# A change to a kernel

A Trainium2 kernel in raw Bass. Each change is traced through the code before it is run; then its result is given, and at the end why.

## The inputs

From the reference program:

~~~python
D_MODEL = 1024
BATCH = 1
SEQ = 256
DEPTH = 2
D_MIX = 2 * D_MODEL
SSD_WIDTH = D_MIX // 2
SSD_HEAD_DIM = 64
SSD_HEADS = SSD_WIDTH // SSD_HEAD_DIM
SSD_GROUPS = 2
SSD_STATE = 64
SSD_CONV = 4
SSD_CHUNK = 128
D_XBC = SSD_WIDTH + 2 * SSD_GROUPS * SSD_STATE
D_SSD_IN = SSD_WIDTH + D_XBC + SSD_HEADS
MLSTM_WIDTH = D_MIX // 4
MLSTM_HEAD_DIM = 128
MLSTM_HEADS = MLSTM_WIDTH // MLSTM_HEAD_DIM
MLSTM_CONV = 4
MLSTM_CHUNK = 128
D_MLSTM_IN = 2 * MLSTM_WIDTH + 2 * MLSTM_HEADS
RWKV_WIDTH = D_MIX // 4
RWKV_HEAD_DIM = 64
RWKV_HEADS = RWKV_WIDTH // RWKV_HEAD_DIM
RWKV_DECAY_RANK = 64
RWKV_AAA_RANK = 64
RWKV_GATE_RANK = 128
D_RWKV_IN = 3 * RWKV_WIDTH + RWKV_DECAY_RANK + RWKV_AAA_RANK + RWKV_GATE_RANK
D_IN = D_SSD_IN + D_MLSTM_IN + D_RWKV_IN
D_FF = 2816
FFN_HALF = 0.5
EPS = 1e-6
RWKV_GN_EPS = 64e-5
_first_inputs = first_inputs
_narrow_inputs = first_inputs
DEPTH_2 = 1
ATTN_WIDTH = D_MODEL // 2
CONV_WIDTH = D_MODEL - ATTN_WIDTH
HEAD_DIM = 64
CONV_K = 3
def setup_inputs(seed=0):
    out = dict(first_inputs(seed))
    for name, value in second_inputs(seed + 1).items():
        if name != "x":
            out[name + "_2"] = value
    return out
def setup_inputs(seed=0):
    import zlib
    import numpy as np
    out = dict(_drawn_inputs(seed))
    spreads = {}
    factors = {}
    for name, (base, spread) in spreads.items():
        noise = np.random.default_rng([zlib.crc32(name.encode()), seed]).standard_normal(out[name].shape)
        drawn = base * np.exp(spread * noise) if base else spread * noise
        out[name] = jnp.asarray(drawn.astype(out[name].dtype))
    for name, factor in factors.items():
        out[name] = (out[name] * factor).astype(out[name].dtype)
    return out
~~~

## The kernel

This version passes the check below. Parts that the changes do not touch are left out, as marked.

~~~python
import collections
from contextlib import ExitStack
import numpy as np
import concourse.bass as bass
from concourse import mybir
F32 = mybir.dt.float32
I32 = mybir.dt.int32
F32R = mybir.dt.float32r
ALU = mybir.AluOpType
ACT = mybir.ActivationFunctionType
AX = mybir.AxisListType
T = 256
# ... lines 13 to 26 left out
    at, out = 0, {}
# ... lines 28 to 49 left out
def in2_at(d, j):
    return 2 * IN2_ORDER.index(2 * d + j // 2) + j % 2
# ... lines 52 to 57 left out
def blocks():
    out = []
    def ffn(f, gu, dn, l):
        for j in range(NF):
            out.append((gu, l, ("pair", j)))
            if f < 4 and j in ada_up(f):
                out.append(("w_ada_2", 0, ("two", 6 * f + ada_up(f).index(j))))
        for n in range(KT):
            out.append((dn, l, ("rows", n, 0)))
            out.append((dn, l, ("rows", n, 1)))
# ... lines 68 to 79 left out
class Signal:
    known = False
    def __init__(self, sem):
        self.sem, self.n, self.at = sem, 0, {}
    def up(self, *event):
        self.n += 1
        if event:
            self.at[event] = self.n
        return self.sem, 1
    def on(self, *event):
        return self.sem, self.at[event] if Signal.known else 1
    def last(self):
        return self.sem, self.n
    def clear(self):
        self.n, self.at = 0, {}
class Blank:
    def wait_ge(self, sem, n):
        return self
    def then_inc(self, sem, n):
        return self
    def matmul(self, *a, **k):
        return self
    def transpose(self, *a, **k):
        return self
    def activation(self, *a, **k):
        return self
    def tensor_tensor(self, *a, **k):
        return self
    def tensor_scalar(self, *a, **k):
        return self
    def scalar_tensor_tensor(self, *a, **k):
        return self
# ... lines 112 to 125 left out
        self.do, self.passed = engine, {}
    def wait_ge(self, sem, n):
        if n > self.passed.get(id(sem), 0):
            self.passed[id(sem)] = n
            self.do.wait_ge(sem, n)
# ... lines 131 to 133 left out
        before = len(out)
        for turn in turns:
            s = turn.split()[0]
            if s != turn and not allowed(turn, done):
                continue
            if done[s] < steps[s] and needs(s, done[s], done):
                out.append(s)
                done[s] += 1
        assert len(out) > before, done
    return out
# ... lines 144 to 159 stand in the diff
    for turn in MIXER_ORDER.split():
        name, _, times = turn.partition("*")
        order.extend([name] * int(times or 1))
    assert collections.Counter(order) == steps, (collections.Counter(order), steps)
    return order
def second_order_of(steps):
    attends = [f"att{j}" for j in range(4)]
    turns = ["proj", "conv", "att0", "att1", "proj", "att2", "att3", "norm0", "first", "norm1"]
    def needs(s, k, done):
        if s == "conv":
            return done["proj"] >= min(2 * in2_at(5, k) + 4, steps["proj"])
        if s in attends:
            j = attends.index(s)
            return done["proj"] >= {0: 2 * in2_at(1, j) + 4, 4: 2 * in2_at(2, j) + 6}.get(k, 0)
        if s == "norm1" and k == 0:
            return done["conv"] == steps["conv"] and done["first"] >= 6
        if s == "norm1" and k == 2:
            return done["first"] == steps["first"]
        if s == "norm0" and k == 0:
            return all(done[n] == steps[n] for n in attends)
        if s == "first":
            return done["proj"] == steps["proj"] and done["norm0"] == steps["norm0"]
        return True
    return in_turns(steps, turns, needs)
def hybrid_kernel(nc, xin, wst, lp, sp2, cst, out):
    ctx = ExitStack()
    with ctx:
# ... lines 187 to 199 left out
        r_pe, r_act, r_dve, r_pool = sig("r_pe"), sig("r_act"), sig("r_dve"), sig("r_pool")
        l_pe, l_act, l_dve = ([sig(f"l_{n}{j}") for j in range(4)] for n in ("pe", "act", "dve"))
# ... lines 202 to 212 left out
        banks = ctx.enter_context(nc.psum_tensor("banks", [128, 8, 512], F32))
        bank = [banks[:, i, :] for i in range(8)]
# ... lines 215 to 227 left out
        X = sb("X", [128, KT, T])
# ... lines 229 to 233 left out
        K64 = sb("K64", [128, 10, 64])
# ... lines 235 to 240 left out
        KP = sb("KP", [128, 80])
        with ExitStack() as part_a:
# ... lines 243 to 245 left out
            LATE = sa("LATE", [128, 16 * T])
# ... lines 247 to 249 left out
            YV = sa("YV", [128, 1344])
            GG = sa("GG", [128, 4, T])
            BC = sa("BC", [128, 2, T])
            GAP = sa("GAP", [128, 640])
            XE = sa("XE", [128, 2048])
            BIG = sa("BIG", [128, 16 * T])
# ... lines 256 to 260 left out
            Y = sa("Y", [128, 16, T])
# ... lines 262 to 297 left out
        def lpc(name, i=0, p=slice(0, 128)):
            return LP[p, LC[name] + i:LC[name] + i + 1]
# ... lines 300 to 405 left out
        def dve_rsqrt(e, signal, src, n, scale, bias, at, event, floor=False):
# ... lines 407 to 497 left out
        i64, lt0 = K64[:, 0, :], K64[:, 9, :]
# ... lines 499 to 633 left out
        def act_ffn(e, f):
# ... lines 635 to 681 left out
            for n in range(KT):
                for h in range(2):
                    if h == 1:
                        src = X2 if f == 4 else X
# ... lines 686 to 835 left out
        us, r_, k_, v_ = tiles(0, 14), tiles(0, 4), tiles(4, 4), tiles(8, 4)
        lw, cu, aa, kn = (late(4 * i) for i in range(4))
        p64 = slice(0, 64)
        rate, mst, scl, w0h, a0h, oka, mid, gf1, m2 = (KP[:, a:b] for a, b in (
# ... lines 840 to 980 left out
                    e.do.activation(TT2[:, i % 3, :], tile_bank(i)[:, 0:T], ACT.Tanh, scale=0.5).then_inc(*p_act.up("first", l, i))
# ... lines 982 to 988 left out
            e.do.tensor_tensor(UP[:, i % 3, 1:T + 1], tile_bank(i)[:, 0:T], ACC[:, :], ALU.mult).then_inc(*p_dve.up("first", l, i))
# ... lines 990 to 1060 left out
        up = UP[:, :, :].rearrange("p n t -> p (n t)")
# ... lines 1062 to 1255 left out
            e.do.tensor_tensor(ex, nmm, cum, ALU.subtract).then_inc(*s_dve.up("rows", l))
# ... lines 1257 to 1334 left out
        yv = YV[:, 0:1024].rearrange("p (n t) -> p n t", t=T)
        ST = YV[:, 1024:1280]
# ... lines 1337 to 1384 left out
        def act_rwkv(e, l):
# ... lines 1386 to 1392 left out
            e.do.activation(gl, gl, ACT.Identity, scale=0.5, bias=halves).then_inc(*r_act.up("gl", l))
            e.wait_ge(*r_dve.on("a0h", l))
            for j in range(4):
                e.wait_ge(*r_pe.on("lora", l, j))
                e.do.activation(lw[:, j, :], bank[2 + j][:, 0:T], ACT.Tanh, scale=0.5, bias=w0h[:, j:j + 1]).then_inc(*r_act.up())
                e.do.activation(aa[:, j, :], bank[2 + j][:, T:2 * T], ACT.Tanh, scale=0.5, bias=a0h[:, j:j + 1]).then_inc(*r_act.up("lora", l, j))
                e.wait_ge(*r_act.last())
                e.do.activation(lw[:, j, :], lw[:, j, :], ACT.Identity, scale=0.5 * LOGW, bias=rates).then_inc(*r_act.up("rate", l, j))
            yield
            for j in range(4):
                e.wait_ge(*r_pe.on("g", l, j))
                e.do.activation(GG[:, j, :], bank[2 + j][:, 0:T], ACT.Copy).then_inc(*r_act.up("g", l, j))
            yield
            for j in range(4):
                e.do.activation(sq_[:, j * T:j * T + T], k_[:, j, :], ACT.Square, scale=lpc("kk", j)).then_inc(*r_act.up("sq", l, j))
            e.do.activation(fl(aa), fl(aa), ACT.Identity, scale=0.5, bias=halves).then_inc(*r_act.up("aa", l))
            yield
            for j in range(4):
                e.do.activation(kn[:, j, :], k_[:, j, :], ACT.Copy, scale=lpc("kk", j)).then_inc(*r_act.up("kn", l, j))
            yield
            for j in range(4):
                e.wait_ge(*r_pe.on("keys", l))
                e.wait_ge(*r_act.last())
                e.do.activation(sq_[:, j * T:j * T + T], aa[:, j, :], ACT.Identity, scale=lpc("ka", j), bias=oka[:, j:j + 1]).then_inc(
# ... lines 1417 to 1421 left out
            e.wait_ge(*r_dve.on("scl", l))
            e.do.activation(scl, scl, ACT.Exp).then_inc(*r_act.up("scl", l))
            for j in range(4):
                e.wait_ge(*r_dve.on("lw", l, j))
                e.do.activation(lw[:, j, :], lw[:, j, :], ACT.Exp).then_inc(*r_act.up("lw", l, j))
                e.do.activation(e1[:, j * T:j * T + T], cu[:, j, :], ACT.Exp).then_inc(*r_act.up())
                e.do.activation(cu[:, j, :], cu[:, j, :], ACT.Exp, scale=-1.0).then_inc(*r_act.up("cu", l, j))
# ... lines 1429 to 1431 left out
        def dve_rwkv(e, l):
# ... lines 1433 to 1436 left out
            for j in range(4):
                e.wait_ge(*r_act.on("rate", l, j))
                e.do.tensor_tensor_scan(cu[:, j, :], BEGINS[:, :], lw[:, j, :], 0.0, ALU.mult, ALU.add).then_inc(*r_dve.up("cu", l))
# ... lines 1440 to 1445 left out
            e.do.tensor_copy(rx_.rearrange("p (n d) -> p n d", d=64), rn.unsqueeze(2).to_broadcast([128, 16, 64])).then_inc(*r_dve.up("rx", l))
            yield
            for j in range(4):
                q = sq_[:, j * T:j * T + T]
                e.wait_ge(*r_act.on("key", l, j))
                e.do.tensor_tensor(k_[:, j, :], k_[:, j, :], q, ALU.mult).then_inc(*r_dve.up())
                e.wait_ge(*r_dve.last())
                e.do.scalar_tensor_tensor(q, r_[:, j, :], lpc("rk", j), k_[:, j, :], ALU.mult, ALU.mult).then_inc(*r_dve.up("rk", l))
            yield
            for j in range(4):
                b = bank[2 + j]
                e.wait_ge(*r_pe.on("bx", l, j))
                e.do.tensor_tensor(Y[:, 12 + j, :], b[:, 0:T], v_[:, j, :], ALU.mult).then_inc(*r_dve.up())
                e.do.tensor_tensor(kn[:, j, :], kn[:, j, :], b[:, T:2 * T], ALU.mult).then_inc(*r_dve.up())
                e.wait_ge(*r_dve.last())
                e.do.tensor_tensor(aa[:, j, :], aa[:, j, :], kn[:, j, :], ALU.mult).then_inc(*r_dve.up("aa", l, j))
                yield
            e.do.tensor_tensor(scl3, cu4[:, :, 0:3, 63], cu4[:, :, 0:3, 31], ALU.subtract).then_inc(*r_dve.up())
            e.wait_ge(*r_dve.last())
            e.do.tensor_tensor(scl3, scl3, cu4[:, :, 1:4, 31], ALU.add).then_inc(*r_dve.up("scl", l))
            e.do.tensor_copy(mid4, cu4[:, :, :, 31]).then_inc(*r_dve.up())
            for j in range(4):
                c4 = cu[:, j, :].rearrange("p (c t) -> p c t", c=4)
                if j == 0:
                    e.wait_ge(*r_dve.last())
                e.do.tensor_tensor(c4, c4, mid[:, 4 * j:4 * j + 4].unsqueeze(2).to_broadcast([128, 4, 64]), ALU.subtract).then_inc(*r_dve.up())
                e.wait_ge(*r_dve.last())
                e.do.tensor_tensor(lw[:, j, :], cu[:, j, :], lw[:, j, :], ALU.subtract).then_inc(*r_dve.up("lw", l, j))
            yield
            for j in range(4):
                e.wait_ge(*r_act.on("lw", l, j))
                e.do.tensor_tensor(kn[:, j, :], kn[:, j, :], lw[:, j, :], ALU.mult).then_inc(*r_dve.up("kn lw", l, j))
                e.wait_ge(*r_act.on("cu", l, j))
                e.do.tensor_tensor(aa[:, j, :], aa[:, j, :], cu[:, j, :], ALU.mult).then_inc(*r_dve.up("aa cu", l, j))
                if j != 2:
                    yield
            e.do.tensor_tensor(fl(k_), fl(k_), fl(cu), ALU.mult).then_inc(*r_dve.up("k", l))
            e.do.tensor_tensor(fl(r_), fl(r_), e1, ALU.mult).then_inc(*r_dve.up("r", l))
# ... lines 1484 to 1486 left out
                    for j in range(3)] + [(RW[:, 768:1536], sq2, RW[:, 1536:1728])]
        vkb = LATE[:, 0:2048].rearrange("p (a j n) -> p a j n", a=2, j=4)
        bk2 = BIG[:, 14 * T:16 * T]
        half = (slice(0, 64), slice(64, 128))
        def level(i):
            return K64[:, 1 + i, :].unsqueeze(1).to_broadcast([128, 4, 64])
        def c4(x):
            return x.rearrange("p (c t) -> p c t", c=4)
        eye4 = i64.unsqueeze(1).to_broadcast([128, 4, 64])
# ... lines 1496 to 1658 stand in the diff
            for j in range(4):
                e.wait_ge(*l_act[j].on("y", l))
                e.do.matmul(bank[2 + j][:, 0:T], cen, yv[:, j, :], start=True, stop=True).then_inc(*r_pe.up("cen", l, j))
            yield
            e.wait_ge(*r_dve.on("lw gg", l, 0))
            for j in range(4):
                e.wait_ge(*r_act.on("squares", l, j))
                for c in range(2):
                    o, s = (c * 4 + j) * 2, j * T + c * 128
# ... lines 1668 to 1679 left out
        def act_fin(e, l):
# ... lines 1681 to 1686 left out
            for j in range(4):
                e.wait_ge(*r_dve.on("y", l, j))
                e.do.activation(y_parts(12 + j)[0], Y[:, 12 + j, :], ACT.Copy).then_inc(*r_act.up("yh", l, 12 + j))
            yield
        def dve_fin(e, l):
            for j in range(4):
                e.wait_ge(*r_act.on("squares", l, j))
                e.do.scalar_tensor_tensor(yv[:, j, :], bank[2 + j][:, 0:T], lpc("lw", j), GG[:, j, :], ALU.mult, ALU.mult).then_inc(
# ... lines 1695 to 1700 left out
            e.do.tensor_copy(frx.rearrange("p (n d) -> p n d", d=64), rn.unsqueeze(2).to_broadcast([128, 16, 64])).then_inc(*r_dve.up("heads rx", l))
            yield
            for j in range(4):
                q, o = yv[:, j, :], Y[:, 12 + j, :]
# ... lines 1705 to 1723 left out
        def pe_ssd(e, l):
            b = bank[7]
            if l == 0:
                e.wait_ge(*in_act.on("lt0"))
            e.wait_ge(*p_dve.on("fourth", l, 19))
            e.wait_ge(*f_dve.on("add", 2 * l, 7))
            for g in range(2):
                for c in range(2):
                    s, pg, o = c * 128, slice(64 * g, 64 * g + 64), (2 * c + g) * 128
# ... lines 1733 to 1796 left out
        def act_ssd(e, l):
            b = bank[7]
            e.wait_ge(*d_pe.on("cb", l))
            e.wait_ge(*p_pe.on("tile", l, 13))
            e.do.activation(MS[:, 0:512], b[:, :], ACT.Copy).then_inc(*d_act.up("cb", l))
            yield
            e.wait_ge(*d_pe.on("bt", l))
            e.do.activation(bt, b[:, 0:128], ACT.Copy).then_inc(*d_act.up("bt", l))
            e.wait_ge(*d_dve.on("dte", l))
            e.do.activation(dte, dte, ACT.Exp).then_inc(*d_act.up("dte", l))
            yield
            for c in range(2):
                yield
                yield
                if c == 0:
                    yield
                    e.wait_ge(*d_pe.on("S0", l))
                    e.do.activation(S0, b[:, :], ACT.Copy).then_inc(*d_act.up("S0", l))
                    yield
                for i in range(4):
                    m4 = m4s[i % 2]
                    e.wait_ge(*d_dve.on("rows", l, c, i))
                    e.do.activation(m4, m4, ACT.Exp).then_inc(*d_act.up("m4", l, c, i))
                    if c:
                        for g in range(2):
                            pg, n = slice(64 * g, 64 * g + 64), 2 * (i % 2)
                            e.do.activation(ces[g][pg, n:n + 2, :], b[pg, 256 * g:256 * g + 256].rearrange("p (h l) -> p h l", h=2), ACT.Exp).then_inc(
                                *d_act.up("ce", l, i))
                    yield
                    yield
            for g in range(2):
                if g:
                    yield
                e.wait_ge(*d_dve.on("gated", l, g))
                e.do.activation((xd, xe)[g].rearrange("p (n t) -> p n t", t=T), Y[:, 4 * g:4 * g + 4, :], ACT.Square).then_inc(*d_act.up("sq", l, g))
            for _ in range(5):
                yield
            for k in range(8):
                e.wait_ge(*d_dve.on("normed", l, k))
                e.do.activation(y_parts(k)[0], Y[:, k, :], ACT.Copy).then_inc(*d_act.up("yh", l, k))
                if k % 2:
                    yield
            yield
        def dve_ssd(e, l):
# ... lines 1841 to 1926 left out
        def act_ahead(e, l):
            e.wait_ge(*d_pe.on("mix", l, 1, 3))
            e.wait_ge(*d_dve.on("mix", l, 1, 3))
            act_high(e, out_turn(l, 0), free=True)
            for _ in range(5):
                yield
            for j in range(4):
                e.wait_ge(*l_pe[j].on("Y", l, 3))
            for n in (1, 2):
                act_high(e, out_turn(l, n), free=True)
            for _ in range(3):
                yield
        def dve_ahead(e, l):
            e.wait_ge(*s_pe.on("out", l, 3))
            e.wait_ge(*s_dve.on("h", l, 3))
            e.wait_ge(*p_dve.on("second", l, 31))
            low_half(e, out_turn(l, 0), 0)
            yield
            low_half(e, out_turn(l, 0), 1)
            for _ in range(4):
                yield
            for j in range(4):
                e.wait_ge(*l_pe[j].on("Y", l, 3))
            dve_low(e, out_turn(l, 1), free=True)
            low_half(e, out_turn(l, 2), 0)
            yield
            low_half(e, out_turn(l, 2), 1)
            yield
            yield
# ... lines 1956 to 1998 left out
                e.do.tensor_tensor(X[:, n, :], bank[n][:, 0:T], X[:, n, :], ALU.add).then_inc(*o_dve.up("add", l, n))
# ... lines 2000 to 2047 left out
                e.wait_ge(*(f_dve.on("add", 3, i) if i < 4 else q_act.on("tile", i - 2 if i >= 6 else i - 4)))
# ... lines 2049 to 2369 left out
        def pe_norm_x2(e, name):
# ... lines 2371 to 2382 left out
            pe_rows(e, b_pe, ("rows", name), bank[7], SM[:, 162:164])
            if name == "mid":
                pe_idle(e, bank[0][:, 0:T], 6)
        def dve_norm_mid(e):
            e.wait_ge(*b_pe.on("sums", "mid"))
            dve_rsqrt(e, b_dve, bank[6][:, 0:2], 2, 1.0 / D, EPS, 160, ("rstd", "mid"))
            e.wait_ge(*b_pe.on("rows", "mid"))
            for k in range(KT):
                e.do.scalar_tensor_tensor(X[:, k, :], X2[:, k, :], g2[:, k:k + 1], bank[7][:, 0:T], ALU.mult, ALU.mult).then_inc(*b_dve.up("normed", k))
# ... lines 2392 to 2396 left out
        def x_low2(e, k):
            e.wait_ge(*b_act.on("xnh2", k))
            e.do.scalar_tensor_tensor(XQL[:, k, 0:T], X[:, k, :], sh2[:, k:k + 1], XQH[:, k, 0:T].bitcast(F32), ALU.add, ALU.subtract).then_inc(
                *b_dve.up("xnl2", k))
        def act_norm_mid(e):
            for k in range(KT):
                e.wait_ge(*b_dve.on("normed", k))
                e.do.activation(XQH[:, k, 0:T], X[:, k, :], ACT.Identity, bias=sh2[:, k:k + 1]).then_inc(*b_act.up("xnh2", k))
                if k % 2:
                    e.do.activation(X[:, k, :], X[:, k, :], ACT.Identity, bias=sh2[:, k:k + 1]).then_inc(*b_act.up("x", k))
            for n in (2, 3):
                act_high(e, turn_of("w_out_2", 0, ("two", n)) + AHEAD)
        def pool_norm_mid(e):
            for k in range(1, KT, 2):
                e.wait_ge(*b_act.on("x", k))
                e.do.tensor_tensor(XQL[:, k, 0:T], X[:, k, :], XQH[:, k, 0:T].bitcast(F32), ALU.subtract).then_inc(*b_pool.up("xnl2", k))
        def dve_norm_end(e):
            e.wait_ge(*b_pe.on("sums", "end"))
            dve_rsqrt(e, b_dve, bank[6][:, 0:2], 2, 1.0 / D, EPS, 160, ("rstd", "end"))
            e.wait_ge(*b_pe.on("rows", "end"))
            for k in range(KT):
                e.do.scalar_tensor_tensor(X[:, k, :], X2[:, k, :], spc("gfin", k), bank[7][:, 0:T], ALU.mult, ALU.mult).then_inc(*b_dve.up("result", k))
        def together(order, parts):
            for name in order:
                if name in parts:
                    next(parts[name], None)
        SECOND = ["proj", "conv", "att0", "att1", "att2", "att3", "norm0", "norm1", "first"]
        def tensor_strands(e, l):
            if l == DEPTH:
                return {"proj": pe_project2(e), "norm0": pe_norm2(e, 0), "norm1": pe_norm2(e, 1), "first": pe_out2_first(e),
# ... lines 2427 to 2446 stand in the diff
            return {"scan": pool_scan(e, l), "fin": pool_fin(e, l), "ssd": pool_ssd(e, l)}
        orders = [None] * (DEPTH + 1)
        def tensor(e):
            pe_begin(e)
            for l in range(DEPTH):
                pe_ffn(e, 2 * l)
                together(orders[l], tensor_strands(e, l))
                pe_out(e, l)
                pe_ffn(e, 2 * l + 1)
# ... lines 2456 to 2498 left out
        def sync(e):
            for half in range(2):
                at = slice(1024 * half, 1024 * half + 1024)
# ... lines 2502 to 2504 left out
                e.do.dma_start(X[:, 4 * half:4 * half + 4, :], xin[:, 4 * half:4 * half + 4, :]).then_inc(s_x[half], 16)
            for i in range(1, len(plan)):
# ... lines 2507 to 2511 left out
                if i in (11, 14):
                    half = (i - 11) // 3
                    p = slice(64 * half, 64 * half + 64)
                    for at, name, n in ((0, "id", 1), (1, "lm", 6), (7, "gs", 1), (8, "gi", 1)):
                        blocks128 = cst[p, CC[name]:CC[name] + 128 * n].rearrange("p (n t) -> p n t", n=n)
                        e.do.dma_start(K64[p, at:at + n, :], blocks128[:, :, 64 * half:64 * half + 64]).then_inc(s_c2, 16)
                if i in (16, 18, 20, 22):
                    quarter = LC["n1"] // 4
                    at = slice((i - 16) // 2 * quarter, (i - 14) // 2 * quarter)
                    e.do.dma_start(LP[:, at], lp[0, :, at]).then_inc(s_lp, 16)
                name, l, what = plan[i]
                if by_tiles(name, what):
                    both = wst[i].rearrange("p (k s t) -> p k s t", k=KT, s=2)
                    for p in range(4):
                        u = 4 * (what[1] - EARLY) + p
                        e.wait_ge(*(p_pe.on("half", l, u - 8) if u >= 8 else freed(place["w_in", l, ("two", EARLY - 3 + u // 4)])))
                        e.do.dma_start(late_weights(ring, l, u).rearrange("p (k t) -> p k t", k=4),
                                       both[:, 4 * (p % 2):4 * (p % 2) + 4, p // 2, :]).then_inc(s_late[u % 8], 16)
                else:
                    if i >= NSLOT:
                        e.wait_ge(*slot_freed(i))
                    n = 11 * 128 if plan[i][2][0] == "rows" else SLOT
# ... lines 2534 to 2540 left out
            for n in range(4):
                e.wait_ge(*b_dve.on("result", 2 * n + 1))
                e.do.dma_start(out[:, 2 * n:2 * n + 2, :], X[:, 2 * n:2 * n + 2, :]).then_inc(s_out, 16)
# ... lines 2544 to 2580 left out
def lay_weights(w):
    plan = blocks()
    out = np.zeros((len(plan), 128, SLOT), np.float32)
    for i, (name, l, what) in enumerate(plan):
        a = w[name][l]
        kind = what[0]
        rows = a.reshape(-1, 128, a.shape[1])
# ... lines 2588 to 2654 left out
    def put(name, v, at=0):
# ... lines 2656 to 2691 left out
~~~

## The check

Each version is built for the chip and then run in the instruction-level simulator with its race detector on. The run must end, and the outputs must be finite and agree with the reference within bounds. A version can fail by a data race, a semaphore race, a deadlock, NaN or inf, wrong values, a read of memory that it has not written, or a refusal by the build. The simulator fills memory that was never written with NaN and refuses most reads of bytes that still belong to an earlier tile.

## Change 1, to the kernel above

~~~diff
--- before.py
+++ after.py
@@ -144,16 +144,13 @@
 MIXER_ORDER = """
 proj*17 scan*2 proj scan proj*11 scan proj*2 scan rwkv scan proj scan rwkv scan proj*3 rwkv scan proj*3 rwkv proj*3
 rwkv*2 scan proj*2 scan rwkv proj scan rwkv proj*2 scan*2 rwkv*2 proj*2 scan ssd proj*3 scan proj scan ssd proj*6 scan
-proj rwkv*3 proj*2 ssd scan rwkv scan proj*2 lane0 scan ssd scan ssd lane2 lane3 proj*2 scan*2 ssd lane0 lane2 lane3
-lane0 lane1 scan ssd proj lane0 lane2 lane1 scan proj ssd lane1 proj ssd lane0 lane1 lane2 lane3 lane1 scan proj scan
-ssd lane1 lane0 lane2 lane0 ssd scan lane2 lane3 lane0 lane1 ssd scan proj ssd proj lane2 lane3 ssd lane0 lane1 lane2
-ssd proj scan proj rwkv scan ssd lane3 lane2 lane1 lane0 scan ssd scan proj*2 ssd lane1 lane2 lane0 lane1 ssd scan
-lane1 lane3 lane2 lane0 lane1 ssd lane0 proj scan ssd proj scan lane2 lane3 scan lane1 ssd proj scan lane0 lane1 scan
-lane2 lane3 lane1 ssd scan proj lane3 lane1 lane2 lane0 lane3 scan lane3 lane2 proj lane1 lane2 proj scan lane3 scan
-lane2 proj ssd lane1 lane0 lane3 ssd lane1 lane0 lane3 scan lane3 lane1 ssd lane0 lane3 proj lane1 scan lane2 lane3
-scan lane0 lane1 ssd lane3 lane2 lane0 lane3 lane2 ssd ahead lane0 ssd lane2 lane3 lane0 ssd lane2 scan lane3 lane2
-ssd lane1 ssd lane0 lane3 lane2 lane0 lane3 lane1 lane2 ahead lane0 lane3 lane1 ssd lane0 lane2 proj ssd scan lane3
-scan proj fin*2 ahead ssd fin ahead*3 fin ahead*2 proj
+proj rwkv*3 proj*2 ssd scan rwkv scan proj*2 duo0*2 scan ssd scan ssd duo1*2 proj*2 scan*2 ssd duo0 duo1 duo0 scan ssd
+proj duo0 duo1 scan proj ssd proj ssd duo0 duo1 scan proj scan ssd duo0 duo1 duo0 ssd scan duo1 duo0 ssd scan proj ssd
+proj duo1 ssd duo0 duo1 ssd proj scan proj rwkv scan ssd duo1 duo0 scan ssd scan proj*2 ssd duo1 duo0 ssd scan duo1
+duo0 ssd duo0 proj scan ssd proj scan duo1 scan ssd proj scan duo0 scan duo1 ssd scan proj duo1 duo0 scan duo1 proj
+duo1 proj scan*2 duo1 proj ssd duo0 ssd duo0 scan ssd duo0 proj scan duo1 scan duo0 ssd duo1 duo0 duo1 ssd ahead duo0
+ssd duo1 duo0 ssd duo1 scan duo1 ssd*2 duo0 duo1 duo0 duo1 ahead duo0 ssd duo0 duo1 proj ssd scan*2 proj fin*2 ahead
+ssd fin ahead*3 fin ahead*2 proj
 """
 def order_of(steps):
     order = []
@@ -1496,163 +1493,242 @@
         def lane_views(j):
             W3, XX, S3 = lane_mem[j]
             return (W3.rearrange("p (m c t) -> p m c t", m=3, c=4), XX, XX[:, 0:256], XX[:, 256:512], W3[:, 0:256], W3[:, 256:512], W3[:, 512:768],
-                    S3[:, 0:64], S3[:, 64:128], S3[:, 128:192], ST[:, 64 * j:64 * j + 64])
+                    S3[:, 0:64], S3[:, 64:128], S3[:, 128:192])
         def key_rows(j, which, c):
             at = 128 * j + 64 * which
             return bk2[:, at:at + 64] if c == 2 else vkb[:, 1, j, 128 * which + 64 * c:128 * which + 64 * c + 64]
-        def each(f):
+        def across(j, p):
+            return half[1 - half.index(p)] if j % 2 else p
+        def state_at(j, c):
+            return GAP[:, 512 + 64 * (j // 2):576 + 64 * (j // 2)] if j % 2 and c % 2 else ST[:, 64 * j:64 * j + 64]
+        def pe_duo(e, l, d):
+            duo = a, b = 2 * d, 2 * d + 1
+            gb, XX, XT, X1, L, Wb, Lm, SA, RH, STs = ({j: lane_views(j)[i] for j in duo} for i in range(10))
+            def both(of, cs=range(4), start=True, stop=True):
+                for c in cs:
+                    for j in duo:
+                        for p in half:
+                            at, x, y = of(j, p, c, slice(64 * c, 64 * c + 64))
+                            m = e.do.matmul(bank[2 + j][across(j, p), at:at + 64], x, y, start=start, stop=stop)
+                            if j == a:
+                                first = m
+                return first, m
+            def alone(j, of, cs=range(4), start=True, stop=True):
+                for c in cs:
+                    for p in half:
+                        at, x, y = of(j, p, c, slice(64 * c, 64 * c + 64))
+                        m = e.do.matmul(bank[2 + j][p, at:at + 64], x, y, start=start, stop=stop)
+                return m
+            def lower(j, p, c, s):
+                return 64 * c, kn[p, j, s], aa[p, j, s]
+            def upper(j, p, c, s):
+                return 256 + 64 * c, aa[p, j, s], kn[p, j, s]
+            for j in duo:
+                e.wait_ge(*r_dve.on("aa cu", l, j))
+            alone(b, lower)
+            alone(b, upper).then_inc(*l_pe[b].up("L", l))
+            alone(a, lower).then_inc(*l_pe[a].up("L", l))
+            yield
+            e.wait_ge(*l_dve[b].on("XT", l))
+            for j in duo:
+                e.wait_ge(*l_act[j].on("L", l))
+            end_a, end_b = both(lambda j, p, c, s: lower(j, p, c, s) if j == b else upper(j, p, c, s))
+            end_a.then_inc(*l_pe[a].up("half", l))
+            end_b.then_inc(*l_pe[b].up("half", l))
+            yield
+            for lev in range(1, 6):
+                for j in duo:
+                    e.wait_ge(*l_dve[j].on("X", l, lev - 1))
+                end_a, end_b = both(lambda j, p, c, s: (64 * c, Lm[j][p, s], XT[j][p, s]))
+                end_a.then_inc(*l_pe[a].up("A", l, lev))
+                end_b.then_inc(*l_pe[b].up("A", l, lev))
+                yield
+                for j in duo:
+                    e.wait_ge(*l_act[j].on("W", l, lev))
+                end_a, end_b = both(lambda j, p, c, s: (64 * c, X1[j][p, s], Wb[j][p, s]))
+                end_b.then_inc(*l_pe[b].up("first B" if lev < 5 else "B", l, lev))
+                if lev < 5:
+                    end_a = alone(a, lambda j, p, c, s: (256 + 64 * c, Wb[j][p, s], X1[j][p, s]))
+                    end_a.then_inc(*l_pe[a].up("B", l, lev))
+                    e.wait_ge(*l_pe[b].on("first B", l, lev))
+                    end_b = alone(b, lambda j, p, c, s: (256 + 64 * c, Wb[j][p, s], X1[j][p, s]))
+                    end_b.then_inc(*l_pe[b].up("B", l, lev))
+                else:
+                    end_a.then_inc(*l_pe[a].up("B", l, lev))
+                yield
+            for j in duo:
+                e.wait_ge(*l_dve[j].on("X", l, 5))
+            e.wait_ge(*r_dve.on("r", l))
+            both(lambda j, p, c, s: (64 * c, v_[p, j, s], i64[p, :]))
+            both(lambda j, p, c, s: (256 + 64 * c, aa[p, j, s], i64[p, :]), range(2))
+            end_a, end_b = both(lambda j, p, c, s: (384 + 64 * c, k_[p, j, s], i64[p, :]), range(2))
+            end_a.then_inc(*l_pe[a].up("rows", l))
+            end_b.then_inc(*l_pe[b].up("rows", l))
+            yield
+            for j in duo:
+                e.wait_ge(*l_act[j].on("rows", l))
+            both(lambda j, p, c, s: (64 * c, k_[p, j, s], kn[p, j, s]))
+            end_a, end_b = both(lambda j, p, c, s: (256 + 64 * c, aa[p, j, s], r_[p, j, s]))
+            end_a.then_inc(*l_pe[a].up("G", l, 0))
+            end_b.then_inc(*l_pe[b].up("G", l, 0))
+            yield
+            for j in duo:
+                e.wait_ge(*l_dve[j].on("G", l, 0))
+            both(lambda j, p, c, s: (64 * c, k_[p, j, s], r_[p, j, s]))
+            both(lambda j, p, c, s: (256, aa[p, j, s], i64[p, :]), (2,))
+            end_a, end_b = both(lambda j, p, c, s: (320, k_[p, j, s], i64[p, :]), (2,))
+            end_a.then_inc(*l_pe[a].up("G", l, 1))
+            end_b.then_inc(*l_pe[b].up("G", l, 1))
+            yield
+            def values(j, p, c, s):
+                return 0, gb[j][p, 0, c, :], vkb[p, 0, j, s]
+            def carried(j, p, c, s):
+                return 0, kn[p, j, s], state_at(j, c)[p, :]
+            def seen(j, p, c, s):
+                return 256 + 64 * c, state_at(j, c)[p, :], r_[p, j, s]
             for c in range(4):
-                for p in half:
-                    m = f(p, slice(64 * c, 64 * c + 64))
-            return m
-        def pe_lane(e, l, j):
-            gb, XX, XT, X1, L, Wb, Lm, SA, RH, STs, st = lane_views(j)
-            b, pe, act, dve = bank[2 + j], l_pe[j], l_act[j], l_dve[j]
-            def product(at, x, y):
-                return each(lambda p, s: e.do.matmul(b[p, at + s.start:at + s.stop], x[p, s], y[p, s], start=True, stop=True))
-            e.wait_ge(*r_dve.on("aa cu", l, j))
-            product(0, kn[:, j, :], aa[:, j, :])
-            product(256, aa[:, j, :], kn[:, j, :]).then_inc(*pe.up("L", l))
+                if c == 0:
+                    for j in duo:
+                        e.wait_ge(*l_act[j].on("bk2", l))
+                    end_a, end_b = both(values, (c,))
+                else:
+                    for j in duo:
+                        e.wait_ge(*l_dve[j].on("ST", l, c))
+                    if c > 1:
+                        e.wait_ge(*l_pe[b].on("Y", l, c - 1))
+                        alone(b, seen, (c - 1,), False, True)
+                    alone(b, carried, (c,), True, False).then_inc(*l_pe[b].up("carried", l, c))
+                    alone(a, values, (c,), True, False)
+                    end_a = alone(a, carried, (c,), False, True)
+                    e.wait_ge(*l_pe[b].on("carried", l, c))
+                    for p in half:
+                        at, x, y = values(b, p, c, slice(64 * c, 64 * c + 64))
+                        end_b = e.do.matmul(bank[2 + b][across(b, p), at:at + 64], x, y, start=False, stop=True)
+                end_a.then_inc(*l_pe[a].up("R", l, c))
+                end_b.then_inc(*l_pe[b].up("R", l, c))
+                yield
+                for j in duo:
+                    e.wait_ge(*l_act[j].on("R", l, c))
+                end_a, end_b = both(lambda j, p, c, s: (64, XT[j][p, s], RH[j][p, :]), (c,))
+                end_a.then_inc(*l_pe[a].up("S", l, c))
+                end_b.then_inc(*l_pe[b].up("S", l, c))
+                yield
+                for j in duo:
+                    e.wait_ge(*l_act[j].on("S", l, c))
+                if c < 3:
+                    both(lambda j, p, c, s: (128, key_rows(j, 0, c)[p, :], SA[j][p, :]), (c,), True, False)
+                    both(lambda j, p, c, s: (128, key_rows(j, 1, c)[p, :], vkb[p, 0, j, s]), (c,), False, True)
+                both(lambda j, p, c, s: (256 + 64 * c, SA[j][p, :], gb[j][p, 1, c, :]), (c,), True, False)
+                end_a, end_b = both(lambda j, p, c, s: (256 + 64 * c, vkb[p, 0, j, s], gb[j][p, 2, c, :]), (c,), False, c == 0)
+                end_b.then_inc(*l_pe[b].up("Y" if c < 3 else "last Y", l, c))
+                if c:
+                    end_a = alone(a, seen, (c,), False, True)
+                end_a.then_inc(*l_pe[a].up("Y", l, c))
+                if c == 3:
+                    e.wait_ge(*l_pe[b].on("last Y", l, c))
+                    alone(b, seen, (c,), False, True).then_inc(*l_pe[b].up("Y", l, c))
+                yield
+        def act_duo(e, l, d):
+            a, b = 2 * d, 2 * d + 1
+            def take(j, src, dst, wait, event, scale=1.0):
+                e.wait_ge(*l_pe[j].on(*wait))
+                e.do.activation(dst, src, ACT.Copy, scale=scale).then_inc(*l_act[j].up(*event))
+            for j in (b, a):
+                take(j, bank[2 + j][:, 0:256], lane_views(j)[4], ("L", l), ("L", l))
+            yield
             yield
             for lev in range(1, 6):
-                e.wait_ge(*dve.on("X", l, lev - 1))
-                product(0, Lm, XT).then_inc(*pe.up("A", l, lev))
-                yield
-                e.wait_ge(*act.on("W", l, lev))
-                m = product(0, X1, Wb)
-                if lev < 5:
-                    m = product(256, Wb, X1)
-                m.then_inc(*pe.up("B", l, lev))
-                yield
-            e.wait_ge(*dve.on("X", l, 5))
-            e.wait_ge(*r_dve.on("r", l))
-            each(lambda p, s: e.do.matmul(b[p, s], v_[p, j, s], i64[p, :], start=True, stop=True))
-            for i, src in enumerate((aa, k_)):
-                for c in range(2):
-                    for p in half:
-                        m = e.do.matmul(b[p, 256 + 128 * i + 64 * c:320 + 128 * i + 64 * c], src[p, j, 64 * c:64 * c + 64], i64[p, :],
-                                        start=True, stop=True)
-            m.then_inc(*pe.up("rows", l))
-            yield
-            e.wait_ge(*act.on("rows", l))
-            product(0, k_[:, j, :], kn[:, j, :])
-            product(256, aa[:, j, :], r_[:, j, :]).then_inc(*pe.up("G", l, 0))
-            yield
-            e.wait_ge(*dve.on("G", l, 0))
-            product(0, k_[:, j, :], r_[:, j, :])
-            for i, src in enumerate((aa, k_)):
-                for p in half:
-                    m = e.do.matmul(b[p, 256 + 64 * i:320 + 64 * i], src[p, j, 128:192], i64[p, :], start=True, stop=True)
-            m.then_inc(*pe.up("G", l, 1))
-            yield
-            e.wait_ge(*act.on("bk2", l))
+                for j in (a, b):
+                    take(j, bank[2 + j][:, 0:256], lane_views(j)[5], ("A", l, lev), ("W", l, lev))
+                yield
+                yield
+            for j in (a, b):
+                take(j, bank[2 + j].rearrange("p (a n) -> p a n", a=2), vkb[:, :, j, :], ("rows", l), ("rows", l))
+            yield
+            yield
+            for j in (a, b):
+                e.wait_ge(*l_dve[j].on("G", l, 1))
+                take(j, bank[2 + j][:, 256:384], bk2[:, 128 * j:128 * j + 128], ("G", l, 1), ("bk2", l))
+            yield
             for c in range(4):
-                s = slice(64 * c, 64 * c + 64)
-                if c:
-                    e.wait_ge(*dve.on("ST", l, c))
-                for p in half:
-                    m = e.do.matmul(b[p, 0:64], gb[p, 0, c, :], vkb[p, 0, j, s], start=True, stop=c == 0)
-                if c:
-                    for p in half:
-                        m = e.do.matmul(b[p, 0:64], kn[p, j, s], st[p, :], start=False, stop=True)
-                m.then_inc(*pe.up("R", l, c))
-                yield
-                e.wait_ge(*act.on("R", l, c))
-                for p in half:
-                    m = e.do.matmul(b[p, 64:128], XT[p, s], RH[p, :], start=True, stop=True)
-                m.then_inc(*pe.up("S", l, c))
-                yield
-                e.wait_ge(*act.on("S", l, c))
-                if c < 3:
-                    for p in half:
-                        e.do.matmul(b[p, 128:192], key_rows(j, 0, c)[p, :], SA[p, :], start=True, stop=False)
-                    for p in half:
-                        e.do.matmul(b[p, 128:192], key_rows(j, 1, c)[p, :], vkb[p, 0, j, s], start=False, stop=True)
-                at = 256 + 64 * c
-                for p in half:
-                    e.do.matmul(b[p, at:at + 64], SA[p, :], gb[p, 1, c, :], start=True, stop=False)
-                for p in half:
-                    m = e.do.matmul(b[p, at:at + 64], vkb[p, 0, j, s], gb[p, 2, c, :], start=False, stop=c == 0)
-                if c:
-                    for p in half:
-                        m = e.do.matmul(b[p, at:at + 64], st[p, :], r_[p, j, s], start=False, stop=True)
-                m.then_inc(*pe.up("Y", l, c))
-                yield
-        def act_lane(e, l, j):
-            gb, XX, XT, X1, L, Wb, Lm, SA, RH, STs, st = lane_views(j)
-            b, pe, act, dve = bank[2 + j], l_pe[j], l_act[j], l_dve[j]
-            e.wait_ge(*pe.on("L", l))
-            e.do.activation(L, b[:, 0:256], ACT.Copy).then_inc(*act.up("L", l))
-            yield
-            for lev in range(1, 6):
-                e.wait_ge(*pe.on("A", l, lev))
-                e.do.activation(Wb, b[:, 0:256], ACT.Copy).then_inc(*act.up("W", l, lev))
-                yield
-                yield
-            e.wait_ge(*pe.on("rows", l))
-            e.do.activation(vkb[:, :, j, :], b.rearrange("p (a n) -> p a n", a=2), ACT.Copy).then_inc(*act.up("rows", l))
-            yield
-            yield
-            e.wait_ge(*dve.on("G", l, 1))
-            e.do.activation(bk2[:, 128 * j:128 * j + 128], b[:, 256:384], ACT.Copy).then_inc(*act.up("bk2", l))
-            yield
-            for c in range(4):
-                e.wait_ge(*pe.on("R", l, c))
-                e.do.activation(RH, b[:, 0:64], ACT.Copy, scale=-1.0).then_inc(*act.up("R", l, c))
-                yield
-                e.wait_ge(*pe.on("S", l, c))
-                e.do.activation(SA, b[:, 64:128], ACT.Copy).then_inc(*act.up("S", l, c))
+                for j in (a, b):
+                    take(j, bank[2 + j][:, 0:64], lane_views(j)[8], ("R", l, c), ("R", l, c), -1.0)
+                yield
+                for j in (a, b):
+                    take(j, bank[2 + j][:, 64:128], lane_views(j)[7], ("S", l, c), ("S", l, c))
                 yield
                 if c == 3:
-                    e.wait_ge(*pe.on("Y", l, 3))
-                    e.do.activation(yv[:, j, :], b[:, 256:512], ACT.Copy).then_inc(*act.up("y", l))
-                yield
-        def dve_lane(e, l, j):
-            gb, XX, XT, X1, L, Wb, Lm, SA, RH, STs, st = lane_views(j)
-            b, pe, act, dve = bank[2 + j], l_pe[j], l_act[j], l_dve[j]
-            e.wait_ge(*act.on("L", l))
-            e.do.tensor_tensor(c4(Wb), c4(L), level(0), ALU.mult).then_inc(*dve.up())
-            e.do.tensor_tensor(c4(XT), c4(b[:, 256:512]), lt0.unsqueeze(1).to_broadcast([128, 4, 64]), ALU.mult).then_inc(*dve.up())
-            e.do.tensor_tensor(c4(Lm), c4(L), level(1), ALU.mult).then_inc(*dve.up())
-            e.wait_ge(*dve.last())
-            e.do.tensor_tensor(c4(X1), eye4, c4(Wb), ALU.subtract).then_inc(*dve.up())
-            e.do.tensor_tensor(c4(XT), eye4, c4(XT), ALU.subtract).then_inc(*dve.up("X", l, 0))
+                    for j in (a, b):
+                        take(j, bank[2 + j][:, 256:512], yv[:, j, :], ("Y", l, 3), ("y", l))
+                yield
+        def dve_duo(e, l, d):
+            a, b = 2 * d, 2 * d + 1
+            gb, XX, XT, X1, L, Wb, Lm, SA, RH, STs = ({j: lane_views(j)[i] for j in (a, b)} for i in range(10))
+            lt4 = lt0.unsqueeze(1).to_broadcast([128, 4, 64])
+            e.wait_ge(*l_pe[b].on("L", l))
+            e.do.tensor_tensor(c4(XT[b]), c4(bank[2 + b][:, 256:512]), lt4, ALU.mult).then_inc(*l_dve[b].up("XT", l))
+            e.wait_ge(*l_act[b].on("L", l))
+            e.do.tensor_tensor(c4(Lm[b]), c4(L[b]), level(1), ALU.mult).then_inc(*l_dve[b].up())
+            e.wait_ge(*l_dve[b].last())
+            e.do.tensor_tensor(c4(XT[b]), eye4, c4(XT[b]), ALU.subtract).then_inc(*l_dve[b].up())
+            e.wait_ge(*l_act[a].on("L", l))
+            e.do.tensor_tensor(c4(Wb[a]), c4(L[a]), level(0), ALU.mult).then_inc(*l_dve[a].up())
+            e.do.tensor_tensor(c4(Lm[a]), c4(L[a]), level(1), ALU.mult).then_inc(*l_dve[a].up())
+            e.wait_ge(*l_dve[a].last())
+            e.do.tensor_tensor(c4(X1[a]), eye4, c4(Wb[a]), ALU.subtract).then_inc(*l_dve[a].up())
+            yield
+            e.wait_ge(*l_pe[a].on("half", l))
+            e.do.tensor_tensor(c4(XT[a]), c4(bank[2 + a][:, 256:512]), lt4, ALU.mult).then_inc(*l_dve[a].up())
+            e.wait_ge(*l_pe[b].on("half", l))
+            e.do.tensor_tensor(c4(Wb[b]), c4(bank[2 + b][:, 0:256]), level(0), ALU.mult).then_inc(*l_dve[b].up())
+            e.wait_ge(*l_dve[a].last())
+            e.do.tensor_tensor(c4(XT[a]), eye4, c4(XT[a]), ALU.subtract).then_inc(*l_dve[a].up("X", l, 0))
+            e.wait_ge(*l_dve[b].last())
+            e.do.tensor_tensor(c4(X1[b]), eye4, c4(Wb[b]), ALU.subtract).then_inc(*l_dve[b].up("X", l, 0))
             yield
             for lev in range(1, 6):
                 if lev < 5:
-                    e.wait_ge(*pe.on("A", l, lev))
-                    e.do.tensor_tensor(c4(Lm), c4(L), level(lev + 1), ALU.mult).then_inc(*dve.up())
+                    for j in (a, b):
+                        e.wait_ge(*l_pe[j].on("A", l, lev))
+                        e.do.tensor_tensor(c4(Lm[j]), c4(L[j]), level(lev + 1), ALU.mult).then_inc(*l_dve[j].up())
                 yield
                 w = 512 if lev < 5 else 256
-                e.wait_ge(*pe.on("B", l, lev))
-                e.do.tensor_tensor(XX[:, 0:w], XX[:, 0:w], b[:, 0:w], ALU.subtract).then_inc(*dve.up("X", l, lev))
-                yield
-            yield
-            e.wait_ge(*pe.on("G", l, 0))
+                for j in (a, b):
+                    e.wait_ge(*l_pe[j].on("B", l, lev))
+                    e.do.tensor_tensor(XX[j][:, 0:w], XX[j][:, 0:w], bank[2 + j][:, 0:w], ALU.subtract).then_inc(*l_dve[j].up("X", l, lev))
+                yield
+            yield
             masks = K64[:, 7:9, :].unsqueeze(2).to_broadcast([128, 2, 4, 64])
-            e.do.tensor_tensor(gb[:, 0:2, :, :], b.rearrange("p (m c t) -> p m c t", m=2, c=4), masks, ALU.mult).then_inc(*dve.up("G", l, 0))
-            yield
-            e.wait_ge(*pe.on("G", l, 1))
-            e.do.tensor_tensor(gb[:, 2, :, :], c4(b[:, 0:256]), K64[:, 8, :].unsqueeze(1).to_broadcast([128, 4, 64]), ALU.mult).then_inc(*dve.up("G", l, 1))
+            for j in (a, b):
+                e.wait_ge(*l_pe[j].on("G", l, 0))
+                e.do.tensor_tensor(gb[j][:, 0:2, :, :], bank[2 + j].rearrange("p (m c t) -> p m c t", m=2, c=4), masks, ALU.mult).then_inc(
+                    *l_dve[j].up("G", l, 0))
+            yield
+            for j in (a, b):
+                e.wait_ge(*l_pe[j].on("G", l, 1))
+                e.do.tensor_tensor(gb[j][:, 2, :, :], c4(bank[2 + j][:, 0:256]), K64[:, 8, :].unsqueeze(1).to_broadcast([128, 4, 64]), ALU.mult).then_inc(
+                    *l_dve[j].up("G", l, 1))
             yield
             for c in range(4):
-                at = 3 * j + min(c, 2)
-                decay = scl[:, at:at + 1]
-                if c == 0:
-                    o = Y[:, 12 + j, :]
-                    e.do.scalar_tensor_tensor(o, o, lpc("lb", j), GG[:, j, :], ALU.add, ALU.mult).then_inc(*r_dve.up("lb", l))
-                elif c < 3:
-                    e.wait_ge(*dve.last())
-                    e.do.tensor_scalar(STs, st, decay, None, ALU.mult).then_inc(*dve.up())
+                decay = {j: scl[:, 3 * j + min(c, 2):3 * j + min(c, 2) + 1] for j in (a, b)}
+                for j in (a, b):
+                    if c == 0:
+                        o = Y[:, 12 + j, :]
+                        e.do.scalar_tensor_tensor(o, o, lpc("lb", j), GG[:, j, :], ALU.add, ALU.mult).then_inc(*r_dve.up("lb", l))
+                    elif c < 3:
+                        e.wait_ge(*l_dve[j].last())
+                        e.do.tensor_scalar(STs[j], state_at(j, c), decay[j], None, ALU.mult).then_inc(*l_dve[j].up())
                 yield
                 yield
                 if c < 3:
-                    e.wait_ge(*pe.on("Y", l, c))
-                    if c == 0:
-                        e.do.tensor_scalar(st, b[:, 128:192], decay, None, ALU.mult).then_inc(*dve.up("ST", l, 1))
-                    else:
-                        e.wait_ge(*dve.last())
-                        e.do.scalar_tensor_tensor(st, b[:, 128:192], decay, STs, ALU.mult, ALU.add).then_inc(*dve.up("ST", l, c + 1))
+                    for j in (a, b):
+                        e.wait_ge(*l_pe[j].on("Y", l, c))
+                        if c == 0:
+                            e.do.tensor_scalar(state_at(j, 1), bank[2 + j][:, 128:192], decay[j], None, ALU.mult).then_inc(*l_dve[j].up("ST", l, 1))
+                        else:
+                            e.wait_ge(*l_dve[j].last())
+                            e.do.scalar_tensor_tensor(state_at(j, c + 1), bank[2 + j][:, 128:192], decay[j], STs[j], ALU.mult, ALU.add).then_inc(
+                                *l_dve[j].up("ST", l, c + 1))
                 yield
         fsq, frx = BIG[:, 0:1024], BIG[:, 1024:2048]
         def pe_fin(e, l):
@@ -2427,20 +2503,20 @@
                         **{f"att{j}": pe_attend(e, j) for j in range(4)}}
             return {"proj": pe_proj(e, l), "scan": pe_scan(e, l), "rwkv": pe_rwkv(e, l), "fin": pe_fin(e, l), "ssd": pe_ssd(e, l),
                     "ahead": pe_ahead(e, l),
-                    **{f"lane{j}": pe_lane(e, l, j) for j in range(4)}}
+                    **{f"duo{d}": pe_duo(e, l, d) for d in range(2)}}
         def scalar_strands(e, l):
             if l == DEPTH:
                 return {"proj": act_project2(e), "norm0": act_norm2(e, 0, "gao"), "norm1": act_norm2(e, 1, "gco"),
                         **{f"att{j}": act_attend(e, j) for j in range(4)}}
             return {"proj": act_proj(e, l), "scan": act_scan(e, l), "rwkv": act_rwkv(e, l), "fin": act_fin(e, l),
-                    "ssd": act_ssd(e, l), "ahead": act_ahead(e, l), **{f"lane{j}": act_lane(e, l, j) for j in range(4)}}
+                    "ssd": act_ssd(e, l), "ahead": act_ahead(e, l), **{f"duo{d}": act_duo(e, l, d) for d in range(2)}}
         def vector_strands(e, l):
             if l == DEPTH:
                 return {"proj": dve_project2(e), "conv": dve_conv2(e), "norm0": dve_norm2(e, 0, "gao"), "norm1": dve_norm2(e, 1, "gco"),
                         "first": dve_out2_first(e),
                         **{f"att{j}": dve_attend(e, j) for j in range(4)}}
             return {"proj": dve_proj(e, l), "scan": dve_scan(e, l), "rwkv": dve_rwkv(e, l), "fin": dve_fin(e, l),
-                    "ssd": dve_ssd(e, l), "ahead": dve_ahead(e, l), **{f"lane{j}": dve_lane(e, l, j) for j in range(4)}}
+                    "ssd": dve_ssd(e, l), "ahead": dve_ahead(e, l), **{f"duo{d}": dve_duo(e, l, d) for d in range(2)}}
         def pool_strands(e, l):
             if l == DEPTH:
                 return {"norm0": pool_norm2(e, 0), "norm1": pool_norm2(e, 1)}
~~~

### Trace

1. Hunks in order.
   - `MIXER_ORDER`: the four `lane` names become `duo0`/`duo1`; other turns move.
   - Strand bodies: `pe_lane`/`act_lane`/`dve_lane` become `pe_duo`/`act_duo`/`dve_duo`. Duo d holds a=2d and b=2d+1, in banks 2+a and 2+b, with semaphores `l_pe/l_act/l_dve[j]`. New events are "XT", "half", "first B", "carried" and "last Y". `across` swaps output halves for odd j. `state_at` uses `GAP[512:640]`.
   - Strand dictionaries: renamed keys.

2. Turn counts. `pe_duo` yields 1 (L) + 1 (half) + 10 (five levels) + 3 (rows, G0, G1) + 12 = 27. `act_duo` gives 2+10+3+12 = 27. `dve_duo` gives 2+10+3+12 = 27. Counting the new text by line, duo0 reaches 4, 9, 12, 16, 22, 27 and duo1 reaches 3, 7, 12, 16, 21, 27. `ssd` totals 33 in the old changed lines and 33 in the new ones; `ahead` is 8 in both. The assertion has no visible reason to fire.

3. Do the swapped halves agree for odd j? `alone(b, lower)` and `alone(b, upper)` write straight, so L, Lm and XT are straight. `both` then recomputes b's lower product swapped, so X1[b] = eye − Wb is swapped. At each level Lm, XT (straight) through `both` give a swapped A, hence a swapped Wb. X1, Wb (swapped) through `both` land straight at 0:256, which is subtracted from XT. `alone(b, Wb, X1)` stays swapped at 256:512, subtracted from X1. All agree.

4. The same for the scan. `vkb`, `bk2` and `gb` come from `both` on straight inputs: swapped. `values` (swapped inputs, `both`) lands straight, and `carried` (kn and state straight, `alone`) also lands straight, so RH is straight. XT, RH through `both` make SA swapped. `key_rows`, SA and `vkb`, all swapped, give a straight state at 128:192. Y is straight, and `seen` through `alone` is straight. The algebra holds for both heads.

5. Can two row tiles write one bank × quadrant together for b? `both` sends row half p to the other half; `alone` sends p to p. Transitions:
   - L to half: `e.wait_ge(*l_dve[b].on("XT", l))`, and that instruction waited for PE's "L".
   - first B to second B: the wait on "first B".
   - B to the next A: the wait on "X", which follows "B".
   - Y to `seen`/`carried`: at c=1 the wait on "ST" follows "Y" 0; at c=2, 3 there is also "Y" c−1.
   - `carried` to `values`: the wait on "carried".
   - c=3: the wait on "last Y".
   Each change of tile is preceded by completion.

6. Do `start=True` matmuls clear bits still needed? The Trainium skill's PSUM page says a first matmul clears bits over the whole 2 KiB bank in the written quadrants. For b at c=1 the Y sum at 320:384 is left open without `seen`. At c=2 `alone(b, seen, (c - 1,), False, True)` comes before `alone(b, carried, (c,), True, False)`, so the bits are still set. At c=3, `seen` for 2 likewise precedes `carried`, and the last `seen` follows its own Y group. R at 0:64 closes before S starts; the 128 group closes before the Y group starts. No open sum loses its bits.

7. Is an old state overwritten before `seen` reads it? For b, ST 1 is in GAP, ST 2 in `ST`, ST 3 in GAP. `seen` of 1 is issued in trip 2 before "Y" 2, and DVE's ST 3 waits for "Y" 2. The alternation is sufficient. Other users of `GAP[512:640]` lie in left-out lines and carry no weight here; the two duos use 512:576 and 576:640.

8. DVE hazards at the start. XT[b] raw, then Lm[b], then `wait_ge(*l_dve[b].last())`, then the subtraction from eye: ordered. X1[a] follows the wait on Wb[a]. `half` guards both later bank reads. X 0 of b is the last count and covers XT[b]'s earlier count. For levels, Lm[j] is rewritten only after "A", its last reader. These close.

9. What orders the two readers of bank 2+b in the first turn? PE: `alone(b, upper).then_inc(*l_pe[b].up("L", l))`. ScalarE's first item is j=b: wait on `("L", l)`, then Copy of `bank[2 + j][:, 0:256]` into L[b]. VectorE's first lines are `e.wait_ge(*l_pe[b].on("L", l))` and `tensor_tensor(c4(XT[b]), c4(bank[2 + b][:, 256:512]), lt4, ...)`. Both wait on the same PE increment and nothing else; `e.wait_ge(*l_act[b].on("L", l))` stands after the VectorE bank read. ScalarE does not wait for "XT".

10. Is that pair harmless because both are reads of disjoint columns? The skill's PSUM page says not: any two of TensorE, ScalarE and VectorE on one bank × quadrant at once raise `PSUM_COLLISION`, ScalarE read with VectorE read included, even at disjoint columns, and readers mostly get wrong data. Both instructions span all 128 partitions of bank 3 (d=0) or bank 5 (d=1).

11. Was it ordered before? The removed `dve_lane` began with `e.wait_ge(*act.on("L", l))` before its read of `b[:, 256:512]`, so ScalarE had finished. In the new code the same care survives elsewhere: `act_duo` waits on `l_dve[j].on("G", l, 1)` before reading 256:384 of the bank whose 0:256 VectorE reads. Only the b start lost it.

12. Remaining bank pairs. A: only ScalarE reads, while VectorE builds Lm from SBUF. B: only VectorE. rows: ScalarE, and PE waits for it. half: VectorE only, and PE's next A waits for X 0. R and S: ScalarE, with PE waiting. Y: VectorE for c<3, with ST gating PE; ScalarE at c=3. For bank 2+a, ScalarE reads L, then PE rewrites it after "L". All ordered.

13. Deadlock: PE's half step needs XT[b] and both L copies, all issued in the first turn and needing only PE's first turn. Later waits look one phase back. "r" is needed at duo turn 13, after the last `rwkv` turn. No cycle appears.

14. Weighing: arithmetic, accumulation bits, row tiles and turn counts come out sound. What remains is two engines released by one increment onto one bank × quadrant with nothing ordering them, four times over two duos and two layers. The forecast is a PSUM bank conflict; the doubt is whether the check reports a collision of two reads.

Verdict before the run: it fails with a data race (chance of passing: 36 in 100).

### Result

The version failed with a data race.

~~~text
PsumBankConflict: PSUM bank conflict (core 0): Activation READ(banks) and the earlier DVE READ(banks) both use PSUM bank 3, partitions 0-31, and nothing orders them: the earlier instruction is DVE instruction #445 and engine Activation is only synchronized with DVE instructions through #441.
Prior Instruction I-17354 : DVE TensorTensor wait:S[l_pe1]>=1 out=[dt.float32@RV_set+2304:[[4608, 128], [1, 256]]] in=[dt.float32@banks_set+1792:[[4096, 128], [1, 256]], dt.float32@K64_set+576:[[640, 128], [0, 4], [1, 64]]] op=AluOpType.mult  update:S[l_dve1]++1
Current Instruction I-13820 : ACT Activation wait:S[l_pe1]>=1 out=[dt.float32@RV_set+1536:[[4608, 128], [1, 256]]] in=[dt.float32@banks_set+1536:[[4096, 128], [1, 256]], 0, 1, 0] func=ActivationFunctionType.Copy  update:S[l_act1]++1
~~~

## Trying a fix

Step 9 found this fault. DVE #445 reads bank 3 columns 256:512 into XT[b], and the Activation copy reads 0:256, both waiting only for l_pe1 at 1. The existing l_act[b] wait for "L" must precede the bank read; the same line serves duo 1.

~~~diff
--- before.py
+++ after.py
@@ -1666,7 +1666,6 @@
             gb, XX, XT, X1, L, Wb, Lm, SA, RH, STs = ({j: lane_views(j)[i] for j in (a, b)} for i in range(10))
             lt4 = lt0.unsqueeze(1).to_broadcast([128, 4, 64])
-            e.wait_ge(*l_pe[b].on("L", l))
+            e.wait_ge(*l_act[b].on("L", l))
             e.do.tensor_tensor(c4(XT[b]), c4(bank[2 + b][:, 256:512]), lt4, ALU.mult).then_inc(*l_dve[b].up("XT", l))
-            e.wait_ge(*l_act[b].on("L", l))
             e.do.tensor_tensor(c4(Lm[b]), c4(L[b]), level(1), ALU.mult).then_inc(*l_dve[b].up())
             e.wait_ge(*l_dve[b].last())
~~~

ScalarE counts "L" after PE's "L" for b, so the moved wait orders the VectorE read after both. No increment changes, and VectorE already waited for that count one instruction later, so no deadlock should arise. The risk is a second fault in left-out lines: another user of GAP[512:640], or lane memory of head 1 or 3 that is now written earlier. The printed orderings look sound, which outweighs it. Chance of passing: 77 in 100.

The patched version passed the check.

The run confirms that the moved wait closes the reported conflict and that no second fault shows in the simulator; the patched version was not run on a chip. It cures the fault in both duos, which share the line. It gives up only the overlap of ScalarE's copy with VectorE's multiply at each duo's start. The removed PE wait is implied. No other place to mend shows in the printed lines. The forecast's risks in left-out lines were guesses, and none appeared.

## Why change 1 failed

The deciding rule is in the message and on the Trainium skill's PSUM page: two engines may not use one bank × quadrant at the same time, even where both only read disjoint columns. Before the change, the wait `e.wait_ge(*act.on("L", l))` at the head of `dve_lane` protected these reads. On a chip the page reports error 1004 and mostly wrong data for such colliding readers, so an overlap there would do harm; no chip was run.

The trace in hindsight. Step 9 decided the case, step 10 supplied the rule for disjoint reads, and step 11 found the wait that had protected the old code. Recounting gives 27 turns for each duo and 8 for `ahead`, as step 2 has them.

The result settles the doubt of step 14: the check does report two reads of one bank. The patched version differs from the failing one only in that wait, so its pass supports steps 3 to 8, 12 and 13 for the simulator. Step 7 left other users of `GAP[512:640]` to left-out lines.

To carry over. When strands are merged and a VectorE read of a PSUM bank is moved ahead of a wait on ScalarE, check whether one PE increment now releases both engines onto that bank, even where both only read disjoint columns.
